# A change to a kernel

A Trainium2 kernel in raw Bass. Each change is traced through the code before it is run; then its result is given, and at the end why.

## The inputs

From the reference program:

~~~python
D_MODEL = 2048
BATCH = 1
SEQ = 256
DEPTH = 1
CHUNK = 64
Q_BLOCK = 128
ROPE_THETA = 10000.0
EPS = 1e-6
MIX_WIDTH = D_MODEL
HEAD_DIM = 128
A_WIDTH = MIX_WIDTH // 2
B_WIDTH = MIX_WIDTH - A_WIDTH
A_HEADS = A_WIDTH // HEAD_DIM
B_HEADS = B_WIDTH // HEAD_DIM
IDX_HEADS = 16
IDX_DIM = 64
TOPK_MAX = 256
SPLITS = (A_WIDTH, A_WIDTH, A_WIDTH, A_WIDTH, IDX_HEADS * IDX_DIM, IDX_DIM, IDX_HEADS,
          B_WIDTH, B_WIDTH, B_WIDTH, B_WIDTH)
N_IN = sum(SPLITS)
DEPTH_2 = 2
N_A = DEPTH_2 // 2
N_B = DEPTH_2 - N_A
POOL_WINDOWS = (2, 4, 8, 16)
N_POOL_GROUPS = len(POOL_WINDOWS)
POOL_GROUP = D_MODEL // N_POOL_GROUPS
N_DIFF_HEADS = D_MODEL // 256
DIFF_HEAD_DIM = D_MODEL // N_DIFF_HEADS // 2
V_HEAD_DIM = 2 * DIFF_HEAD_DIM
ROT_DIM = DIFF_HEAD_DIM // 4
ROPE_THETA_2 = 500000.0
D_FF = -(-8 * D_MODEL // (3 * 256)) * 256
_drawn_inputs = setup_inputs
def setup_inputs(seed=0):
    out = dict(first_inputs(seed))
    for name, value in second_inputs(seed + 1).items():
        if name != "x":
            out[name + "_2"] = value
    return out
def setup_inputs(seed=0):
    import zlib
    import numpy as np
    out = dict(_drawn_inputs(seed))
    spreads = {}
    factors = {'norm_g': 6.629,
     'q_norm_g': 8.0,
     'k_norm_g': 8.0,
     'idx_k_norm_g': 8.0,
     'hgrn_lb_logits': 8.0,
     'hgrn_norm_g': 27.035,
     'lambda_k1_2': 200.0,
     'lambda_k2_2': 200.0,
     'norm_mix_pre_2': 8.0,
     'norm_mix_post_2': 8.0,
     'norm_ffn_pre_2': 6.196,
     'norm_ffn_post_2': 8.0,
     'pool_scale_2': 6.328,
     'kv_norm_2': 8.0,
     'subln_gain_2': 38.973,
     'lambda_q1_2': 8.0}
    for name, (base, spread) in spreads.items():
        noise = np.random.default_rng([zlib.crc32(name.encode()), seed]).standard_normal(out[name].shape)
        drawn = base * np.exp(spread * noise) if base else spread * noise
        out[name] = jnp.asarray(drawn.astype(out[name].dtype))
    for name, factor in factors.items():
        out[name] = (out[name] * factor).astype(out[name].dtype)
    return out
~~~

## The kernel

This version passes the check below. Parts that the changes do not touch are left out, as marked.

~~~python
import numpy as np
import concourse.bass as bass
from concourse import mybir
F32 = mybir.dt.float32
F32R = mybir.dt.float32r
I32 = mybir.dt.int32
ALU = mybir.AluOpType
ACT = mybir.ActivationFunctionType
AX = mybir.AxisListType
P = 128
D = 2048
KT = D // P
T = 256
TT = T // P
HALF = 512
GW = 2 * HALF
SEG = 1024
# ... lines 18 to 65 left out
class Stage:
    def __init__(self, name, groups, slabs, kt, halves, width, tiles, src, lhs, cols=SLAB, direct=False):
        self.name, self.groups, self.slabs, self.kt = name, groups, slabs, kt
# ... lines 69 to 73 left out
    def bank(self, t, n):
        return TT * t + n
# ... lines 76 to 78 left out
    for st in stages:
        st.slab0, st.bank0, st.raw0 = slab, list(bank_uses), list(used)
        st.raw_per_group = [sum(1 for s in range(st.slabs) if s % RAW == r) for r in range(RAW)]
# ... lines 82 to 85 left out
        st.back = {}
# ... lines 87 to 98 left out
def build(nc, t_in, out):
# ... lines 100 to 102 left out
    def at(name, shape, kb, dtype=F32):
        return nc.alloc_sbuf_tensor_at(name, shape, dtype, offset=base + int(kb * KB))
    def sem(name):
        sems[name] = nc.alloc_semaphore(name)
        return sems[name]
    RAW0, HI0, LO0, X0, A0, G0, S0 = 0, 32, 48, 64, 80, 112, 200
# ... lines 109 to 116 left out
    qiT = at("qiT", [P, IDX_H // 2, T], A0 + 16)
    kiT = at("kiT", [P, T], A0 + 24)
    score = at("score", [P, TT, T], A0 + 25)
    keep = at("keep", [P, TT, T], A0 + 27)
    r_b = at("r_b", [P, HEADS, T], A0)
    r_k = at("r_k", [P, HEADS, T], A0 + 8)
    r_qs = at("r_qs", [P, HEADS, T], A0 + 16)
    r_e = at("r_e", [P, HEADS, T], A0 + 24)
    m_a = at("m_a", [P, TT, D], A0)
    gain_a = at("gain_a", [P, D], A0 + 16)
    q2T = at("q2T", [P, 2 * DIFF_H, T], A0)
    s2 = at("s2", [P, 4, 2, T], A0 + 16)
    w2 = at("w2", [P, 4, T], A0 + 24)
    w2T = at("w2T", [P, 4, TT, P], A0 + 28)
    g_hi = at("g_hi", [P, FT, T], G0, F32R)
# ... lines 132 to 160 left out
    mod_row = at("mod_row", [P, 4 * SEG], G0 + 48)
    m_g = at("m_g", [P, TT, D], G0)
    gain_g = at("gain_g", [P, D], G0 + 16)
    pscale = at("pscale", [P, D], G0 + 24)
    xn = at("xn", [P, TT, D], G0 + 32)
    bands = at("bands", [P, len(POOL_W), TT, T], G0 + 48)
    kv = at("kv", [P, 4, TT, GW], G0)
    q2 = at("q2", [P, TT, D], G0 + 48)
# ... lines 169 to 177 left out
    gcols = at("gcols", [P, 8, KT], S0 + 0.5)
    gated = at("gated", [P, TT, HALF], S0 + 1)
    ik2 = at("ik2", [P, TT, P], S0 + 1)
    pstat = at("pstat", [P, 5, 32], S0 + 2)
    stats = at("stats", [P, 256], S0 + 5)
    c_split2 = at("c_split2", [P, KT, 2], S0 + 6, F32R)
    c_hi, c_lo = c_split2[:, :, 0], c_split2[:, :, 1]
    ones = stats[:, 250:251]
# ... lines 186 to 189 left out
    rstd, c_col, lb_col = stats[:, 12:14], at("c_col", [P, KT], S0 + 6.3125), at("lb_col", [P, KT], S0 + 6.375)
    gs, sh = at("gs", [P, KT], S0 + 6.4375), at("sh", [P, KT], S0 + 7.5)
# ... lines 192 to 197 left out
    N_MIX, N_POOL, N_FFN0, N_KV, N_Q, N_FFN1, B_SHIFT, B_SCALE = range(8)
    acc = nc.alloc_psum_tensor("acc", [P, 4, HALF], F32)
    wk = nc.alloc_psum_tensor("wk", [P, 4, HALF], F32)
# ... lines 201 to 224 left out
    S = Stage
    st_ada = S("ada", 4, 8, 2, 2, HALF, 1, wide(ada_w, 0, 4), c_pair)
    st_in1 = S("in1", 5, 8, 2, 2, HALF, 2, wide(w_in, 0, 5), h)
# ... lines 228 to 230 left out
    st_out = S("out", 2, 8, 2, 2, HALF, 2, wide(t_in["w_out"][0]), h)
    st_pool = S("pool", 2, 2, 4, 2, HALF, 2, pool_src, h)
    st_gu = [S(f"gu{l}", FG, 8, 2, 2, HALF, 2, ffn_src(l), h) for l in range(2)]
    st_down = [S(f"down{l}", 2, FT // 2, 2, 2, HALF, 2, wide(t_in["w_ffn_down_2"][l]), gt) for l in range(2)]
    st_kv = S("kv", 4, 8, 2, 2, HALF, 2, wide(t_in["w_kv_2"]), h)
    st_q = S("q", 2, 8, 2, 2, HALF, 2, wide(t_in["w_q_2"][0]), h)
    st_o = S("o", 2, 8, 2, 2, HALF, 2, wide(t_in["w_o_2"][0]), h)
# ... lines 238 to 241 left out
    raw_landed = [sem(f"raw_landed{r}") for r in range(RAW)]
    gate_used = sem("gate_used")
    hi_made = sem("hi_made")
    slab_split = sem("slab_split")
    slab_used = sem("slab_used")
    acc_done = [sem(f"acc_done{b}") for b in range(4)]
    acc_free = [sem(f"acc_free{b}") for b in range(4)]
    consts_in, rows_in, gains_in, x_in, pos_in, bc_in, phase_in = (
        sem(n) for n in ("consts_in", "rows_in", "gains_in", "x_in", "pos_in", "bc_in", "phase_in"))
    m_gained = sem("m_gained")
    gate_b_in, pool_in, post0_in, diff_in, post1_in = (
        sem(n) for n in ("gate_b_in", "pool_in", "post0_in", "diff_in", "post1_in"))
# ... lines 254 to 261 stand in the diff
    g_turned, g_hi_made, g_ready = sem("g_turned"), sem("g_hi_made"), sem("g_ready")
    m_squares = sem("m_squares")
    prepared = sem("prepared")
    stored = sem("stored")
    lb_ready, lb_exp, gates_silu, rg_ready = sem("lb_ready"), sem("lb_exp"), sem("gates_silu"), sem("rg_ready")
    a_turned, a_out_act, a_out_vec = sem("a_turned"), sem("a_out_act"), sem("a_out_vec")
    i_scored, i_relu, i_summed = sem("i_scored"), sem("i_relu"), sem("i_summed")
    a_scored, a_masked, a_max, a_exp = sem("a_scored"), sem("a_masked"), sem("a_max"), sem("a_exp")
    a_pturned, a_pT, a_summed, a_mixed = sem("a_pturned"), sem("a_pT"), sem("a_summed"), sem("a_mixed")
    r_turned, r_act, r_forget, r_log = sem("r_turned"), sem("r_act"), sem("r_forget"), sem("r_log")
    r_d_last, r_d_mid, r_exp, r_kl_ready = sem("r_d_last"), sem("r_d_mid"), sem("r_exp"), sem("r_kl_ready")
    r_qe_ready, r_klturned, r_klout, r_scored = sem("r_qe_ready"), sem("r_klturned"), sem("r_klout"), sem("r_scored")
    r_masked, r_added, r_state, r_summed = sem("r_masked"), sem("r_added"), sem("r_state"), sem("r_summed")
    r_squared, r_mixed = sem("r_squared"), sem("r_mixed")
    k2_rotated, q2_rotated = sem("k2_rotated"), sem("q2_rotated")
    d_turned, d_out_act, d_out_vec = sem("d_turned"), sem("d_out_act"), sem("d_out_vec")
    d_scored, d_masked, d_max, d_exp = sem("d_scored"), sem("d_masked"), sem("d_max"), sem("d_exp")
    d_combined, d_wturned, d_wT, d_summed = sem("d_combined"), sem("d_wturned"), sem("d_wT"), sem("d_summed")
    d_squared, d_copied, d_normed = sem("d_squared"), sem("d_copied"), sem("d_normed")
    lam_sums, lam_exp, mix1_in, vec_drained = sem("lam_sums"), sem("lam_exp"), sem("mix1_in"), sem("vec_drained")
# ... lines 282 to 292 left out
    def free_at(st, g, t, n):
        b = st.bank(t, n)
        return acc_free[b], g + (st.bank0[b] + 2)
# ... lines 296 to 312 left out
    for st in stages:
        st.done0 = list(done)
# ... lines 315 to 352 left out
        for i, st in enumerate(stages):
# ... lines 354 to 372 left out
    def _(pe):
        pe.sem_inc(slab_used, CREDIT)
        def product(st, g, s):
            pe.wait_ge(slab_split, slab_no(st, g, s) + 1)
            slot = s % SPLIT
            if st.lhs is h:
                k_end = (2 * g + s + 1) * 4 if st is st_pool else (s + 1) * st.kt
                pe.wait_ge(h_ready, KT * turn_no[st.name] + k_end)
            if st.lhs is gt:
                pe.wait_ge(g_ready, 2 + 2 * FG * (1 + (st is st_down[1])))
            kts = KT if st.lhs is not gt else FT
            for t in range(st.tiles):
                for n in ([s] if st is st_pool else range(st.halves)):
                    b = st.bank(t, n)
                    if s == 0 or st is st_pool:
                        pe.wait_ge(acc_free[b], g + (st.bank0[b] + 1))
                    for kk in range(st.kt):
                        k = s * st.kt + kk
                        first, last = k == 0, k == kts - 1
                        if st is st_pool:
                            k, first, last = (2 * g + s) * 4 + kk, kk == 0, kk == 3
                        a = (kk if st is st_pool else kk * st.halves + n) * st.width
                        w_hi, w_lo = hi[:, slot, a:a + st.width], lo[:, slot, a:a + st.width]
                        o = acc[0:2, b, :] if st is st_ada else acc[:, b, 0:st.width]
                        if st is st_ada:
                            pe.matmul(o, st.lhs(k), w_hi, start=first, stop=False)
                            mm = pe.matmul(o, st.lhs(k), w_lo, start=False, stop=last)
                            continue
                        l_hi, l_lo = st.lhs(k, t)
                        pe.matmul(o, l_hi, w_hi, start=first, stop=False)
                        pe.matmul(o, l_hi, w_lo, start=False, stop=False)
                        mm = pe.matmul(o, l_lo, w_hi, start=False, stop=last)
                    ends_slab = (t == st.tiles - 1) and (st is st_pool or n == st.halves - 1)
                    if ends_slab:
                        mm.then_inc(slab_used, 1)
                    elif last:
                        mm.then_inc(acc_done[b], 1)
        def run(st):
            if st.groups == 1 or st is st_pool:
                for g in range(st.groups):
                    for s in range(st.slabs):
                        product(st, g, s)
            else:
                with pe.Fori(0, st.groups) as g:
                    for s in range(st.slabs):
                        product(st, g, s)
        def turner(block_of):
            def fill(i):
                for kk in range(2):
                    for t in range(TT):
                        c = kk * TT + t
# ... lines 424 to 431 stand in the diff
            for i in range(4):
                turn(i)
            product(st, 0, 0)
            turn(4)
            turn(5)
            product(st, 0, 1)
            turn(6)
            turn(7)
            for s in range(2, slabs):
                product(st, 0, s)
            if slabs == st.slabs and st.groups == 2:
                for s in range(st.slabs):
                    product(st, 1, s)
            elif slabs == st.slabs:
# ... lines 446 to 464 stand in the diff
        run(st_small)
        run(st_in2)
        pieces = [0]
        def gate_pieces(count):
            for _ in range(count):
# ... lines 470 to 477 left out
                if k == 0:
                    pe.wait_ge(acc_free[b], st_gate.bank0[b] + 1)
# ... lines 480 to 627 left out
        pe.wait_ge(xn_ready, 4)
# ... lines 629 to 637 left out
        def ffn(l):
            st = st_gu[l]
            def turn_gated(g):
                for t in range(TT):
                    pe.wait_ge(*free_at(st, g, t, 1))
                for i in range(2):
                    pe.wait_ge(g_ready, 2 * g + (2 * FG * l + i + 1))
                    for kk in range(2):
                        for t in range(TT):
                            c = 2 * i + kk
# ... lines 648 to 654 stand in the diff
                for s in range(2):
                    product(st, g + 1, s)
                turn_gated(g)
            for s in range(2, st.slabs):
# ... lines 659 to 669 stand in the diff
                pe.wait_ge(h_ready, KT * 6)
            if i == 8:
# ... lines 672 to 712 left out
        for j in range(ND + 1):
# ... lines 714 to 716 left out
                d_turns(j)
            if j >= 1:
# ... lines 719 to 725 stand in the diff
        steps = [0]
        def step(ins):
            steps[0] += 1
            ins.then_inc(act_step, 1)
            act.wait_ge(act_step, steps[0])
        def conv(st, g, s):
            r, slot = s % RAW, s % SPLIT
# ... lines 733 to 745 stand in the diff
                evac(g)
                if after:
                    conv(*after, 1)
                if post:
# ... lines 750 to 763 stand in the diff
                    src = wk[:, i % 4, kk * T:(kk + 1) * T]
                    if gain is None:
                        ins = act.activation(h_hi[:, k, :], src, ACT.Copy)
                    elif shift is None:
                        ins = act.activation(h_hi[:, k, :], src, ACT.Copy, scale=gain[:, k:k + 1])
                    else:
                        ins = act.activation(h_hi[:, k, :], src, ACT.Identity, bias=shift[:, k:k + 1],
                                             scale=gain[:, k:k + 1])
                    ins.then_inc(h_hi_made, 1)
        def squares(j):
            for t in range(TT):
                if j == 0:
                    act.wait_ge(x_in, 16 * TT)
                else:
                    act.wait_ge(x_ready, 2 * (j - 1) + t + 1)
                act.activation(xn[:, t], x[:, t], ACT.Square, accum_out=stats[:, t:t + 1]).then_inc(x_squares, 1)
        for i, (name, l) in enumerate((("norm_g", 0), ("norm_mix_pre_2", 0), ("norm_ffn_pre_2", 0), ("kv_norm_2", None),
                                       ("norm_mix_pre_2", 1), ("norm_ffn_pre_2", 1))):
            v = t_in[name] if l is None else t_in[name][l]
            act.dma_start(rows[i * KT:(i + 1) * KT, :], v.rearrange("(k p) -> k p", p=P)).then_inc(gains_in, 16)
# ... lines 784 to 788 left out
        act.activation(c_col[:], c_col[:], ACT.Silu).then_inc(c_silu, 1)
        act.wait_ge(c_silu, 1)
        act.activation(c_hi, c_col[:], ACT.Copy).then_inc(c_silu, 1)
        conv(st_ada, 0, 0)
        conv(st_ada, 0, 1)
        act.wait_ge(lb_ready, 1)
        act.activation(lb_col[:], lb_col[:], ACT.Exp).then_inc(lb_exp, 1)
# ... lines 796 to 811 stand in the diff
                    bank_wait(act, st, g, t, 0)
                    act.activation(proj[:, g + seg0, t, 0:HALF], acc[:, st.bank(t, 0), :], ACT.Copy
                                   ).then_inc(acc_free[st.bank(t, 0)], 1)
            return evac
        def small_evac(g):
            for t in range(TT):
                bank_wait(act, st_small, g, t, 0)
                act.activation(ikw[:, t, :], acc[:, st_small.bank(t, 0), 0:SMALL], ACT.Copy
# ... lines 820 to 826 stand in the diff
        run(st_in2, seg_evac(st_in2, 5))
        drain_out(1)
        act.wait_ge(seg_out, 2)
        for seg in (A_G, R_G):
            act.activation(proj[:, seg], proj[:, seg], ACT.Silu).then_inc(gates_silu, 1)
        dsts = [(qiT, 2 * b2) for b2 in range(4)] + [(None, 0)] + [(qT, 2 * hp) for hp in range(4)] + \
               [(kT, 2 * hp) for hp in range(4)]
        for i in range(0, len(dsts), 2):
# ... lines 835 to 837 left out
            act.activation(dst, wk[:, i % 4, 0:dst.shape[1]], ACT.Copy).then_inc(a_out_act, 1)
        for j in range(16):
# ... lines 840 to 844 left out
            act.activation(relu[:, j % 4, :, 0:nk], wk[:, j % 4, :].rearrange("p (e k) -> p e k", e=2)[:, :, 0:nk],
                           ACT.Relu, scale=IDX_D ** -0.5).then_inc(i_relu, 1)
# ... lines 847 to 871 left out
        for i in range(8):
# ... lines 873 to 875 left out
            act.activation(dst, wk[:, i % 4, :], ACT.Sigmoid if i < 4 else ACT.Silu).then_inc(r_act, 1)
# ... lines 877 to 882 left out
        act.activation(r_ke[:], r_e[:], ACT.Exp, scale=-1.0).then_inc(r_exp, 1)
        act.activation(r_b[:], r_b[:], ACT.Exp).then_inc(r_exp, 1)
        for i in range(4):
            t, quad = i // 2, i % 2
            act.wait_ge(r_klturned, i + 1)
            act.activation(r_klT[:, t, 4 * quad:4 * quad + 4, :].rearrange("p a d -> p (a d)"), wk[:, i, :], ACT.Copy
                           ).then_inc(r_klout, 1)
        for i in range(4):
            t, quad = i // 2, i % 2
            act.wait_ge(r_summed, i + 1)
# ... lines 893 to 902 stand in the diff
                    qt = 2 * g + n
                    if norm_no or g or i:
                        act.wait_ge(m_squares, 8 * norm_no + 4 * g + i)
                    src = acc[:, st.bank(t, n), :]
                    if st is st_pool:
                        act.wait_ge(*free_at(st, g, t, n))
                        src = m_g[:, t, qt * HALF:(qt + 1) * HALF]
                    else:
                        bank_wait(act, st, g, t, n)
                    act.activation(gated[:, t, :], src, ACT.Square,
                                   accum_out=stats[:, 16 + 4 * t + qt:17 + 4 * t + qt]).then_inc(m_squares, 1)
            return evac
        run(st_pool, m_evac(st_pool, 0))
        def ffn(l):
            st = st_gu[l]
# ... lines 918 to 950 stand in the diff
        for i in range(0, 16, 2):
            act.wait_ge(d_turned, i + 1)
            hp = i % 8
            dst = (k2T if i < 8 else q2T)[:, 2 * hp:2 * hp + 2, :].rearrange("p a t -> p (a t)")
            act.activation(dst, wk[:, i % 4, :], ACT.Copy).then_inc(d_out_act, 1)
# ... lines 956 to 970 left out
        def d_squares(j):
# ... lines 972 to 974 left out
            act.activation(gated[:, 0, 0:VD], wk[:, 3, 0:VD], ACT.Square, accum_out=ssd[:, j:j + 1]).then_inc(d_squared, 1)
        ND = TT * DIFF_H
        d_exps(0)
        for j in range(ND):
            if j + 1 < ND:
                d_exps(j + 1)
            d_wts(j)
# ... lines 982 to 990 stand in the diff
        steps, drained = [0], [0]
        def step(ins):
            steps[0] += 1
            ins.then_inc(vec_step, 1)
            vec.wait_ge(vec_step, steps[0])
        def conv(st, g, s):
            r, slot = s % RAW, s % SPLIT
# ... lines 998 to 1010 stand in the diff
                evac(g)
                if after:
                    conv(*after, 1)
                if post:
# ... lines 1015 to 1026 stand in the diff
            for _ in range(3):
# ... lines 1028 to 1035 stand in the diff
                    src = wk[:, i % 4, kk * T:(kk + 1) * T]
                    if gain is None:
                        vec.tensor_tensor(h_lo[:, k, :], src, h_hi[:, k, :], ALU.subtract).then_inc(h_ready, 1)
                    elif shift is None:
                        vec.scalar_tensor_tensor(out=h_lo[:, k, :], in0=src, scalar=gain[:, k:k + 1],
                                                 in1=h_hi[:, k, :], op0=ALU.mult, op1=ALU.subtract).then_inc(h_ready, 1)
                    else:
                        if k >= 2:
                            vec.wait_ge(h_ready, KT * j + k - 1)
# ... lines 1045 to 1053 stand in the diff
            vec.sem_inc(acc_free[b], 1)
        vec.sem_inc(g_ready, 2)
        vec.wait_ge(rows_turned, 1)
        vec.tensor_copy(c_col[:], wk[:, 1, 0:KT]).then_inc(cols_out, 1)
        step(vec.tensor_copy(lb_col[:], wk[:, 1, KT:2 * KT]))
        vec.wait_ge(c_silu, 2)
        step(vec.memset(ones, 1.0))
        vec.tensor_tensor(c_lo, c_col[:], c_hi, ALU.subtract).then_inc(c_split, 1)
# ... lines 1062 to 1083 left out
        for c in (C1, C2, C3):
            step(vec.scalar_tensor_tensor(out=A[2], in0=A[3], scalar=-c, in1=A[2], op0=ALU.mult, op1=ALU.add))
        PI = float(np.nextafter(np.float32(np.pi), np.float32(0)))
        step(vec.tensor_scalar(A[0], A[2], PI, -PI, ALU.min, ALU.max))
        step(vec.tensor_scalar(A[3], A[0], -1.0, None, ALU.mult))
# ... lines 1089 to 1103 stand in the diff
                    bank_wait(vec, st, g, t, 1)
                    vec.tensor_scalar(proj[:, g + seg0, t, HALF:SEG], acc[:, st.bank(t, 1), :], 1.0, None, ALU.mult
                                      ).then_inc(acc_free[st.bank(t, 1)], 1)
# ... lines 1107 to 1113 stand in the diff
        drain_out()
        def gate_evac(g):
            vec.wait_ge(gate_used, st_gate.slabs * (g + 1))
            for n in range(2):
# ... lines 1118 to 1120 left out
                vec.tensor_tensor(gate[:, b * HALF:(b + 1) * HALF], acc[:, b, :], gate[:, b * HALF:(b + 1) * HALF], ALU.add
                                  ).then_inc(acc_free[b], 1)
# ... lines 1123 to 1241 left out
        for i in range(4):
            t, quad = i // 2, i % 2
            for c in range(4):
                hd = 4 * quad + c
                o = proj[:, R_G, t, hd * HD:(hd + 1) * HD]
                vec.scalar_tensor_tensor(out=o, in0=acc[:, i, c * P:(c + 1) * P], scalar=rr[:, 4 * i + c:4 * i + c + 1],
# ... lines 1248 to 1254 stand in the diff
                    b = st_out.bank(t, n)
                    c = slice((2 * g + n) * HALF, (2 * g + n + 1) * HALF)
                    bank_wait(vec, st_out, g, t, n)
                    vec.tensor_tensor(gated[:, t, :], acc[:, b, :], gate[:, c], ALU.mult).then_inc(acc_free[b], 1)
                    vec.wait_ge(*free_at(st_out, g, t, n))
                    ins = vec.tensor_tensor(x[:, t, c], x[:, t, c], gated[:, t, :], ALU.add)
                    if g == 1 and n == 1:
                        ins.then_inc(x_ready, 1)
# ... lines 1263 to 1271 stand in the diff
                    b = st_pool.bank(t, n)
                    c = slice((2 * g + n) * HALF, (2 * g + n + 1) * HALF)
                    bank_wait(vec, st_pool, g, t, n)
                    vec.tensor_tensor(m_g[:, t, c], acc[:, b, :], pscale[:, c], ALU.mult).then_inc(acc_free[b], 1)
        def m_evac(st, buf, gain, gain_in, norm_no):
            def evac(g):
                for i, (t, n) in enumerate(bank_order(st)):
                    b = st.bank(t, n)
                    c = slice((2 * g + n) * HALF, (2 * g + n + 1) * HALF)
                    vec.wait_ge(m_squares, 8 * norm_no + 4 * g + i + 1)
                    if g == 0 and i == 0:
                        vec.wait_ge(gain_in, 16)
                    vec.tensor_tensor(buf[:, t, c], acc[:, b, :], gain[:, c], ALU.mult).then_inc(acc_free[b], 1)
            return evac
        def add_normed(i, m, ready=None):
            vec.wait_ge(m_squares, 8 * (i + 1))
            step(vec.tensor_reduce(stats[:, 8:10], stats[:, 16:24].rearrange("p (t q) -> p t q", t=TT), AX.X, ALU.add))
            rsqrt(stats[:, 10:12], stats[:, 8:10], D, stats[:, 4:6], stats[:, 6:8])
            if ready:
                vec.wait_ge(*ready)
            else:
# ... lines 1293 to 1340 stand in the diff
        drained[0] += 1
        vec.wait_ge(vec_drained, drained[0])
        qv = q2[:].rearrange("p t (h d) -> p t h d", d=HD)
# ... lines 1344 to 1352 left out
        vec.tensor_tensor(x2, tm[2], tm[3], ALU.add).then_inc(q2_rotated, 1)
        step(vec.tensor_tensor(lam4[:, 0:2, :], lam4[:, 0:2, :], lam4[:, 2:4, :], ALU.mult))
        vec.tensor_reduce(lam_s, lam4[:, 0:2, :], AX.X, ALU.add).then_inc(lam_sums, 1)
# ... lines 1356 to 1376 left out
        def d_combine(j):
# ... lines 1378 to 1386 left out
            vec.scalar_tensor_tensor(out=w2[:, j % 4, 0:nk], in0=s2[:, j % 4, 1, 0:nk], scalar=r[:, 1:2],
                                     in1=w2[:, j % 4, 0:nk], op0=ALU.mult, op1=ALU.add).then_inc(d_combined, 1)
# ... lines 1389 to 1402 left out
        rsqrt(dstd, ssd, VD, stats[:, 216:232], stats[:, 232:248])
        for j in range(ND):
            t, hd = j // DIFF_H, j % DIFF_H
# ... lines 1406 to 1415 stand in the diff
        steps = [0]
        def step(ins):
            steps[0] += 1
            ins.then_inc(pool_step, 1)
            pool.wait_ge(pool_step, steps[0])
        def rsqrt(n, count):
            ss, t1, t2, y = (pstat[:, i, 0:count] for i in range(4))
            step(pool.tensor_scalar(t1, ss, 1.0 / n, EPS, ALU.mult, ALU.add))
            step(pool.tensor_scalar(y.bitcast(I32), t1.bitcast(I32), -0.5, float(0x5F3759DF), ALU.mult, ALU.add))
            step(pool.tensor_scalar(t1, t1, -0.5, None, ALU.mult))
            for _ in range(3):
                step(pool.tensor_tensor(t2, y, y, ALU.mult))
                step(pool.tensor_tensor(t2, t2, t1, ALU.mult))
                step(pool.tensor_scalar(t2, t2, 1.5, None, ALU.add))
                step(pool.tensor_tensor(y, y, t2, ALU.mult))
            return y
# ... lines 1432 to 1445 left out
            pool.dma_start(dst[:], t_in["consts"][:, a:a + w]).then_inc(phase_in, 16)
        pool.dma_start(pos_i[:], t_in["positions"].rearrange("b (t p) -> p (b t)", p=P),
# ... lines 1448 to 1453 stand in the diff
        pool.wait_ge(seg_out_a, 2)
        for t in range(TT):
# ... lines 1456 to 1467 left out
        pool.drain().then_inc(prepared, 1)
# ... lines 1469 to 1546 left out
~~~

## The check

Each version is built for the chip and then run in the instruction-level simulator with its race detector on. The run must end, and the outputs must be finite and agree with the reference within bounds. A version can fail by a data race, a semaphore race, a deadlock, NaN or inf, wrong values, a read of memory that it has not written, or a refusal by the build. The simulator fills memory that was never written with NaN and refuses most reads of bytes that still belong to an earlier tile.

## Change 1, to the kernel above

~~~diff
--- before.py
+++ after.py
@@ -254,8 +254,10 @@
     vec_step, act_step, pool_step = sem("vec_step"), sem("act_step"), sem("pool_step")
     rows_turned, cols_out, c_silu, c_split = sem("rows_turned"), sem("cols_out"), sem("c_silu"), sem("c_split")
     angles_ready, tables_ready = sem("angles_ready"), sem("tables_ready")
-    row_out, mod_turned, mod_ready = sem("row_out"), sem("mod_turned"), sem("mod_ready")
+    mod_turned, mod_ready = sem("mod_turned"), sem("mod_ready")
     x_squares, xn_ready, x_ready = sem("x_squares"), sem("xn_ready"), sem("x_ready")
+    x_half = sem("x_half")
+    rstd_ready = sem("rstd_ready")
     turned, h_hi_made, h_ready = sem("turned"), sem("h_hi_made"), sem("h_ready")
     seg_out = sem("seg_out")
     seg_out_a = sem("seg_out_a")
@@ -424,8 +426,12 @@
                         ins = pe.transpose(wk[:, i % 4, c * P:(c + 1) * P], block_of(2 * i + kk, t), ident[:])
                 return ins
             return fill
-        def turn_and_start(j, fill, st, slabs):
+        def turn_and_start(j, fill, st, slabs, x_at=None):
             def turn(i):
+                if x_at and i == 0:
+                    pe.wait_ge(x_half, x_at - 2)
+                if x_at and i == 4:
+                    pe.wait_ge(x_ready, x_at)
                 if 8 * j + i >= 4:
                     pe.wait_ge(h_ready, 2 * (8 * j + i - 4) + 2)
                 fill(i).then_inc(turned, 1)
@@ -446,19 +452,35 @@
                 with pe.Fori(1, st.groups) as g:
                     for s in range(st.slabs):
                         product(st, g, s)
+        def x_block(k, t):
+            return x[:, t, k * P:(k + 1) * P]
         def xn_block(k, t):
             return xn[:, t, k * P:(k + 1) * P]
         pe.wait_ge(consts_in, 16)
         pe.wait_ge(rows_in, 16 * 2)
         pe.transpose(wk[:, 1, 0:2 * KT], rows2[:], ident[0:2 * KT, 0:2 * KT]).then_inc(rows_turned, 1)
+        pe.wait_ge(c_split, 1)
+        product(st_ada, 0, 0)
+        product(st_ada, 0, 1)
         pe.wait_ge(gains_in, 16 * 7)
         pe.transpose(wk[:, 0, 0:P], rows[:], ident[:]).then_inc(rows_turned, 1)
-        pe.wait_ge(c_split, 1)
-        run(st_ada)
-        pe.wait_ge(row_out, 1)
-        for k in range(2 * KT):
-            ins = pe.matmul(wk[:, 0, k:k + 1], mod_row[0:2, k * P:(k + 1) * P], ones[0:2], start=True, stop=True)
-        ins.then_inc(mod_turned, 1)
+        for s in range(2, st_ada.slabs):
+            product(st_ada, 0, s)
+        def mod_columns(g):
+            for k in range(GW // P):
+                ins = pe.matmul(wk[:, 3, g * (GW // P) + k:g * (GW // P) + k + 1],
+                                mod_row[0:2, g * GW + k * P:g * GW + (k + 1) * P],
+                                ones[0:2], start=True, stop=True)
+            return ins
+        for g in range(1, st_ada.groups):
+            for s in range(3):
+                product(st_ada, g, s)
+            mod_columns(g - 1)
+            for s in range(3, st_ada.slabs):
+                product(st_ada, g, s)
+        for n in range(2):
+            pe.wait_ge(*free_at(st_ada, st_ada.groups - 1, 0, n))
+        mod_columns(st_ada.groups - 1).then_inc(mod_turned, 1)
         pe.wait_ge(xn_ready, 2)
         pe.wait_ge(mod_ready, 1)
         turn_and_start(0, turner(xn_block), st_in1, 8)
@@ -648,7 +670,7 @@
                             ins = pe.transpose(wk[:, i, (kk * TT + t) * P:(kk * TT + t + 1) * P],
                                                gated[:, t, c * P:(c + 1) * P], ident[:])
                     ins.then_inc(g_turned, 1)
-            turn_and_start((3, 7)[l], turner(xn_block), st, 2)
+            turn_and_start((3, 7)[l], turner(x_block), st, 2, x_at=4 + 4 * l)
             with pe.Fori(0, FG - 1) as g:
                 for s in range(2, st.slabs):
                     product(st, g, s)
@@ -659,11 +681,9 @@
                 product(st, FG - 1, s)
             turn_gated(FG - 1)
             run(st_down[l])
-        pe.wait_ge(xn_ready, 6)
         ffn(0)
-        pe.wait_ge(xn_ready, 8)
-        turn_and_start(4, turner(xn_block), st_kv, 8)
-        turn_and_start(5, turner(xn_block), st_q, 8)
+        turn_and_start(4, turner(x_block), st_kv, 8, x_at=6)
+        turn_and_start(5, turner(x_block), st_q, 8)
         for i in range(16):
             if i == 0:
                 pe.wait_ge(k2_rotated, 1)
@@ -719,7 +739,6 @@
                 d_values(j - 1)
         pe.wait_ge(d_normed, ND)
         turn_and_start(6, turner(lambda k, t: o2[:, t, k * P:(k + 1) * P]), st_o, 8)
-        pe.wait_ge(xn_ready, 10)
         ffn(1)
     @block.scalar
     def _(act):
@@ -733,13 +752,11 @@
             act.wait_ge(raw_landed[r], landed_at(st, g, s))
             act.wait_ge(slab_used, CREDIT + slab_no(st, g, s) - st.back["split", s] + 1)
             act.activation(hi[:, slot, 0:st.cols], raw[:, r, 0:st.cols], ACT.Copy).then_inc(hi_made, 1)
-        def run(st, evac, post=None):
+        def run(st, evac, post=None, begun=False, between=None):
             ahead = 3 if post else 2
             nxt = follow.get(st.name)
-            if post:
-                conv(st, 0, 2)
-            def rest(g, after):
-                for s in range(ahead, st.slabs):
+            def rest(g, after, first=ahead):
+                for s in range(first, st.slabs):
                     conv(st, g, s)
                 if after:
                     conv(*after, 0)
@@ -750,14 +767,20 @@
                     if after and after[0] is st:
                         conv(*after, 2)
                     post(g)
-            if st.groups == 2:
-                rest(0, (st, 1))
-            elif st.groups > 1:
-                with act.Fori(0, st.groups - 1) as g:
+            first = 4 if begun else ahead
+            if st.groups > 1:
+                rest(0, (st, 1), first)
+                if between:
+                    between()
+                first = ahead
+            if st.groups > 2:
+                with act.Fori(1, st.groups - 1) as g:
                     rest(g, (st, g + 1))
-            rest(st.groups - 1, (nxt, 0) if nxt else None)
-        def split_turned(j, gain=None, shift=None):
+            rest(st.groups - 1, (nxt, 0) if nxt else None, first)
+        def split_turned(j, st, gain=None, shift=None):
             for i in range(KT // 2):
+                if i in (4, 6) and st is not st_pool:
+                    conv(st, 0, i // 2)
                 act.wait_ge(turned, 8 * j + i + 1)
                 for kk in range(2):
                     k = 2 * i + kk
@@ -796,16 +819,14 @@
         act.wait_ge(angles_ready, 1)
         act.activation(sine[:].rearrange("p t f -> p (t f)"), ang[:, 0, :], ACT.Sin).then_inc(tables_ready, 1)
         act.activation(cosine[:].rearrange("p t f -> p (t f)"), ang[:, 1, :], ACT.Sin).then_inc(tables_ready, 1)
-        squares(0)
         def ada_evac(g):
             for n in range(2):
                 bank_wait(act, st_ada, g, 0, n)
                 ins = act.activation(mod_row[0:2, bass.ds((g * 2 + n) * HALF, HALF)], acc[0:2, n, :], ACT.Copy)
                 ins.then_inc(acc_free[n], 1)
-        run(st_ada, ada_evac)
-        act.drain().then_inc(row_out, 1)
+        run(st_ada, ada_evac, between=lambda: squares(0))
         act.wait_ge(mod_ready, 1)
-        split_turned(0, gain=gs, shift=sh)
+        split_turned(0, st_in1, gain=gs, shift=sh)
         def seg_evac(st, seg0):
             def evac(g):
                 for t in range(TT):
@@ -820,7 +841,7 @@
                                ).then_inc(acc_free[st_small.bank(t, 0)], 1)
         def drain_out(n):
             act.drain().then_inc(seg_out_a, n)
-        run(st_in1, seg_evac(st_in1, 0))
+        run(st_in1, seg_evac(st_in1, 0), begun=True)
         drain_out(1)
         run(st_small, small_evac)
         drain_out(1)
@@ -893,10 +914,10 @@
             act.activation(r_sq[:, i].rearrange("p a d -> p (a d)"), acc[:, i, :], ACT.Square).then_inc(r_squared, 1)
         conv(st_out, 0, 0)
         conv(st_out, 0, 1)
-        split_turned(1)
-        run(st_out, lambda g: None)
+        split_turned(1, st_out)
+        run(st_out, lambda g: None, begun=True)
         squares(1)
-        split_turned(2, gain=gcols[:, N_POOL, :])
+        split_turned(2, st_pool, gain=gcols[:, N_POOL, :])
         def m_evac(st, norm_no):
             def evac(g):
                 for i, (t, n) in enumerate(bank_order(st)):
@@ -918,33 +939,37 @@
             def evac(g):
                 for t in range(TT):
                     bank_wait(act, st, g, t, 0)
-                    act.activation(gated[:, t, :], acc[:, st.bank(t, 0), :], ACT.Silu
-                                   ).then_inc(acc_free[st.bank(t, 0)], 1)
+                    act.activation(gated[:, t, :], acc[:, st.bank(t, 0), :], ACT.Silu,
+                                   scale=rstd[:, t:t + 1]).then_inc(acc_free[st.bank(t, 0)], 1)
             def post(g):
                 for i in range(2):
                     act.wait_ge(g_turned, 2 * g + (2 * FG * l + i + 1))
                     act.activation(g_hi[:, bass.ds(4 * g + 2 * i, 2), :].rearrange("p k t -> p (k t)"), wk[:, i, :],
                                    ACT.Copy).then_inc(g_hi_made, 1)
-            split_turned(3 if l == 0 else 7, gain=gcols[:, (N_FFN0, N_FFN1)[l], :])
-            run(st, evac, post)
+            split_turned(3 if l == 0 else 7, st, gain=gcols[:, (N_FFN0, N_FFN1)[l], :])
+            squares(2 + 2 * l)
+            act.wait_ge(x_squares, 2 * (3 + 2 * l))
+            act.wait_ge(rstd_ready, (1, 3)[l])
+            run(st, evac, post, begun=True)
             run(st_down[l], m_evac(st_down[l], 1 + 2 * l))
-        squares(2)
         ffn(0)
+        split_turned(4, st_kv, gain=gcols[:, N_KV, :])
         squares(3)
-        split_turned(4, gain=gcols[:, N_KV, :])
+        act.wait_ge(rstd_ready, 2)
         def kv_evac(g):
             for t in range(TT):
                 bank_wait(act, st_kv, g, t, 0)
-                act.activation(kv[:, g, t, 0:HALF], acc[:, st_kv.bank(t, 0), :], ACT.Copy).then_inc(acc_free[st_kv.bank(t, 0)], 1)
-        run(st_kv, kv_evac)
+                act.activation(kv[:, g, t, 0:HALF], acc[:, st_kv.bank(t, 0), :], ACT.Copy,
+                               scale=rstd[:, t:t + 1]).then_inc(acc_free[st_kv.bank(t, 0)], 1)
+        run(st_kv, kv_evac, begun=True)
         drain_out(1)
-        split_turned(5, gain=gcols[:, N_Q, :])
+        split_turned(5, st_q, gain=gcols[:, N_Q, :])
         def q_evac(g):
             for t in range(TT):
                 bank_wait(act, st_q, g, t, 0)
-                act.activation(q2[:, t, g * GW:g * GW + HALF], acc[:, st_q.bank(t, 0), :], ACT.Copy
-                               ).then_inc(acc_free[st_q.bank(t, 0)], 1)
-        run(st_q, q_evac)
+                act.activation(q2[:, t, g * GW:g * GW + HALF], acc[:, st_q.bank(t, 0), :], ACT.Copy,
+                               scale=rstd[:, t:t + 1]).then_inc(acc_free[st_q.bank(t, 0)], 1)
+        run(st_q, q_evac, begun=True)
         drain_out(1)
         act.wait_ge(lam_sums, 1)
         act.activation(lam_e[:], lam_s[:], ACT.Exp).then_inc(lam_exp, 1)
@@ -982,9 +1007,8 @@
             if j >= 1:
                 d_squares(j - 1)
         d_squares(ND - 1)
-        split_turned(6)
-        run(st_o, m_evac(st_o, 2))
-        squares(4)
+        split_turned(6, st_o)
+        run(st_o, m_evac(st_o, 2), begun=True)
         ffn(1)
     @block.vector
     def _(vec):
@@ -998,13 +1022,11 @@
             vec.wait_ge(hi_made, slab_no(st, g, s) + 1)
             vec.tensor_tensor(lo[:, slot, 0:st.cols], raw[:, r, 0:st.cols], hi[:, slot, 0:st.cols], ALU.subtract
                               ).then_inc(slab_split, 1)
-        def run(st, evac, post=None):
+        def run(st, evac, post=None, begun=False, between=None):
             ahead = 3 if post else 2
             nxt = follow.get(st.name)
-            if post:
-                conv(st, 0, 2)
-            def rest(g, after):
-                for s in range(ahead, st.slabs):
+            def rest(g, after, first=ahead):
+                for s in range(first, st.slabs):
                     conv(st, g, s)
                 if after:
                     conv(*after, 0)
@@ -1015,12 +1037,16 @@
                     if after and after[0] is st:
                         conv(*after, 2)
                     post(g)
-            if st.groups == 2:
-                rest(0, (st, 1))
-            elif st.groups > 1:
-                with vec.Fori(0, st.groups - 1) as g:
+            first = 4 if begun else ahead
+            if st.groups > 1:
+                rest(0, (st, 1), first)
+                if between:
+                    between()
+                first = ahead
+            if st.groups > 2:
+                with vec.Fori(1, st.groups - 1) as g:
                     rest(g, (st, g + 1))
-            rest(st.groups - 1, (nxt, 0) if nxt else None)
+            rest(st.groups - 1, (nxt, 0) if nxt else None, first)
         def rsqrt(y, ss, n, t1, t2):
             step(vec.tensor_scalar(t1, ss, 1.0 / n, EPS, ALU.mult, ALU.add))
             step(vec.tensor_scalar(y.bitcast(I32), t1.bitcast(I32), -0.5, float(0x5F3759DF), ALU.mult, ALU.add))
@@ -1028,8 +1054,10 @@
                 step(vec.tensor_tensor(t2, y, y, ALU.mult))
                 step(vec.scalar_tensor_tensor(out=t2, in0=t2, scalar=-0.5, in1=t1, op0=ALU.mult, op1=ALU.mult))
                 step(vec.scalar_tensor_tensor(out=y, in0=t2, scalar=1.5, in1=y, op0=ALU.add, op1=ALU.mult))
-        def split_turned(j, gain=None, shift=None):
+        def split_turned(j, st, gain=None, shift=None):
             for i in range(KT // 2):
+                if i in (4, 6) and st is not st_pool:
+                    conv(st, 0, i // 2)
                 vec.wait_ge(h_hi_made, KT * j + 2 * i + 2)
                 for kk in range(2):
                     k = 2 * i + kk
@@ -1045,9 +1073,12 @@
                         step(vec.tensor_scalar(h_raw[:, k % 2], src, gain[:, k:k + 1], shift[:, k:k + 1], ALU.mult,
                                                ALU.add))
                         vec.tensor_tensor(h_lo[:, k, :], h_raw[:, k % 2], h_hi[:, k, :], ALU.subtract).then_inc(h_ready, 1)
-        def normalize(j):
+        def row_scale(j):
             vec.wait_ge(x_squares, 2 * j + 2)
             rsqrt(rstd[:], stats[:, 0:2], D, stats[:, 4:6], stats[:, 6:8])
+            vec.sem_inc(rstd_ready, 1)
+        def normalize(j):
+            row_scale(j)
             for t in range(TT):
                 vec.tensor_scalar(xn[:, t], x[:, t], rstd[:, t:t + 1], None, ALU.mult).then_inc(xn_ready, 1)
         for b in range(4):
@@ -1089,15 +1120,14 @@
         step(vec.tensor_tensor(A[3], A[3], A[0], ALU.max))
         vec.tensor_scalar(A[1], A[3], -1.0, float(np.pi / 2), ALU.mult, ALU.add).then_inc(angles_ready, 1)
         step(vec.tensor_copy(mask_i[:], chunk_causal[:]))
-        normalize(0)
         run(st_ada, lambda g: None)
         vec.wait_ge(mod_turned, 1)
-        step(vec.tensor_tensor(sh[:], wk[:, 0, 0:KT], gcols[:, B_SHIFT, :], ALU.add))
-        step(vec.tensor_tensor(gs[:], wk[:, 0, KT:2 * KT], gcols[:, B_SCALE, :], ALU.add))
+        step(vec.tensor_tensor(sh[:], wk[:, 3, 0:KT], gcols[:, B_SHIFT, :], ALU.add))
+        step(vec.tensor_tensor(gs[:], wk[:, 3, KT:2 * KT], gcols[:, B_SCALE, :], ALU.add))
         vec.scalar_tensor_tensor(out=gs[:], in0=gs[:], scalar=1.0, in1=gcols[:, N_MIX, :], op0=ALU.add, op1=ALU.mult
                                  ).then_inc(mod_ready, 1)
         vec.wait_ge(mod_ready, 1)
-        split_turned(0, gain=gs, shift=sh)
+        split_turned(0, st_in1, gain=gs, shift=sh)
         def seg_evac(st, seg0):
             def evac(g):
                 for t in range(TT):
@@ -1107,7 +1137,7 @@
             return evac
         def drain_out(n=1):
             vec.drain().then_inc(seg_out, n)
-        run(st_in1, seg_evac(st_in1, 0))
+        run(st_in1, seg_evac(st_in1, 0), begun=True)
         drain_out()
         run(st_small, lambda g: None)
         run(st_in2, seg_evac(st_in2, 5))
@@ -1248,7 +1278,7 @@
                                          in1=o, op0=ALU.mult, op1=ALU.mult).then_inc(r_mixed, 1)
         conv(st_out, 0, 0)
         conv(st_out, 0, 1)
-        split_turned(1)
+        split_turned(1, st_out)
         def x_evac(g):
             for t in range(TT):
                 for n in range(2):
@@ -1263,9 +1293,9 @@
                         vec.wait_ge(x_ready, t + 1)
                     else:
                         step(ins)
-        run(st_out, x_evac)
+        run(st_out, x_evac, begun=True)
         normalize(1)
-        split_turned(2, gain=gcols[:, N_POOL, :])
+        split_turned(2, st_pool, gain=gcols[:, N_POOL, :])
         def pool_evac(g):
             for n in range(2):
                 for t in range(TT):
@@ -1293,48 +1323,50 @@
                 vec.drain().then_inc(vec_drained, 1)
                 drained[0] += 1
                 vec.wait_ge(vec_drained, drained[0])
-            for t in range(TT):
-                vec.scalar_tensor_tensor(out=x[:, t], in0=m[:, t], scalar=stats[:, 10 + t:11 + t], in1=x[:, t],
-                                         op0=ALU.mult, op1=ALU.add).then_inc(x_ready, 1)
+            for signal, c in ((x_half, slice(0, D // 2)), (x_ready, slice(D // 2, D))):
+                for t in range(TT):
+                    vec.scalar_tensor_tensor(out=x[:, t, c], in0=m[:, t, c], scalar=stats[:, 10 + t:11 + t],
+                                             in1=x[:, t, c], op0=ALU.mult, op1=ALU.add).then_inc(signal, 1)
         vec.wait_ge(pool_in, 48)
         run(st_pool, pool_evac)
         add_normed(0, m_g, (m_gained, 8))
-        normalize(2)
         def ffn(l):
             st = st_gu[l]
             def evac(g):
                 for t in range(TT):
                     vec.wait_ge(*free_at(st, g, t, 0))
                     bank_wait(vec, st, g, t, 1)
-                    vec.tensor_tensor(gated[:, t, :], gated[:, t, :], acc[:, st.bank(t, 1), :], ALU.mult
-                                      ).then_inc(acc_free[st.bank(t, 1)], 1)
+                    vec.scalar_tensor_tensor(out=gated[:, t, :], in0=acc[:, st.bank(t, 1), :], scalar=rstd[:, t:t + 1],
+                                             in1=gated[:, t, :], op0=ALU.mult, op1=ALU.mult).then_inc(acc_free[st.bank(t, 1)], 1)
             def post(g):
                 for i in range(2):
                     vec.wait_ge(g_hi_made, 2 * g + (2 * FG * l + i + 1))
                     k = bass.ds(4 * g + 2 * i, 2)
                     vec.tensor_tensor(g_lo[:, k, :].rearrange("p k t -> p (k t)"), wk[:, i, :],
                                       g_hi[:, k, :].rearrange("p k t -> p (k t)"), ALU.subtract).then_inc(g_ready, 1)
-            split_turned(3 if l == 0 else 7, gain=gcols[:, (N_FFN0, N_FFN1)[l], :])
-            run(st, evac, post)
+            split_turned(3 if l == 0 else 7, st, gain=gcols[:, (N_FFN0, N_FFN1)[l], :])
+            row_scale(2 + 2 * l)
+            run(st, evac, post, begun=True)
             run(st_down[l], m_evac(st_down[l], m_a, gain_a, (post0_in, post1_in)[l], 1 + 2 * l))
             add_normed(1 + 2 * l, m_a)
         ffn(0)
-        normalize(3)
-        split_turned(4, gain=gcols[:, N_KV, :])
+        split_turned(4, st_kv, gain=gcols[:, N_KV, :])
+        row_scale(3)
         def kv_evac(g):
             for t in range(TT):
                 b = st_kv.bank(t, 1)
                 bank_wait(vec, st_kv, g, t, 1)
-                vec.tensor_scalar(kv[:, g, t, HALF:GW], acc[:, b, :], 1.0, None, ALU.mult).then_inc(acc_free[b], 1)
-        run(st_kv, kv_evac)
+                vec.tensor_scalar(kv[:, g, t, HALF:GW], acc[:, b, :], rstd[:, t:t + 1], None, ALU.mult).then_inc(acc_free[b], 1)
+        run(st_kv, kv_evac, begun=True)
         drain_out()
-        split_turned(5, gain=gcols[:, N_Q, :])
+        split_turned(5, st_q, gain=gcols[:, N_Q, :])
         def q_evac(g):
             for t in range(TT):
                 b = st_q.bank(t, 1)
                 bank_wait(vec, st_q, g, t, 1)
-                vec.tensor_copy(q2[:, t, g * GW + HALF:(g + 1) * GW], acc[:, b, :]).then_inc(acc_free[b], 1)
-        run(st_q, q_evac)
+                vec.tensor_scalar(q2[:, t, g * GW + HALF:(g + 1) * GW], acc[:, b, :], rstd[:, t:t + 1], None,
+                                  ALU.mult).then_inc(acc_free[b], 1)
+        run(st_q, q_evac, begun=True)
         vec.wait_ge(diff_in, 16 * 7)
         vec.wait_ge(seg_out_a, 5)
         vec.drain().then_inc(vec_drained, 1)
@@ -1406,10 +1438,9 @@
             o = o2[:, t, hd * VD:(hd + 1) * VD]
             vec.scalar_tensor_tensor(out=o, in0=o, scalar=dstd[:, j:j + 1], in1=sub_g[:], op0=ALU.mult, op1=ALU.mult
                                      ).then_inc(d_normed, 1)
-        split_turned(6)
-        run(st_o, m_evac(st_o, m_g, gain_g, mix1_in, 2))
+        split_turned(6, st_o)
+        run(st_o, m_evac(st_o, m_g, gain_g, mix1_in, 2), begun=True)
         add_normed(2, m_g)
-        normalize(4)
         ffn(1)
     @block.gpsimd
     def _(pool):
@@ -1448,6 +1479,11 @@
                        allow_slow_non_contiguous=True).then_inc(pos_in, 16)
         for name, dst in (("q_norm_g", qn_g), ("k_norm_g", kn_g), ("idx_k_norm_g", ik_g), ("hgrn_norm_g", rn_g)):
             pool.dma_start(dst[:], t_in[name][0:1, :].to_broadcast([P, dst.shape[1]])).then_inc(bc_in, 16)
+        pool.wait_ge(x_squares, 2)
+        step(pool.tensor_copy(pstat[:, 0, 0:2], stats[:, 0:2]))
+        y = rsqrt(D, 2)
+        for t in range(TT):
+            pool.tensor_tensor(xn[:, t], x[:, t], y[:, t:t + 1].to_broadcast([P, D]), ALU.mult).then_inc(xn_ready, 1)
         pool.wait_ge(tables_ready, 2)
         pool.wait_ge(bc_in, 64)
         pool.wait_ge(seg_out, 1)
~~~

### Trace

1. The hunks, in order:
   - Semaphores: `row_out` goes; `x_half` and `rstd_ready` come.
   - PE `turn_and_start` gains `x_at` waits, and `x_block` reads `x`.
   - PE start: the `rows` transpose moves behind two ada products; ada is unrolled; `mod_columns` writes wk bank 3 instead of 0.
   - PE ffn/kv/q transpose `x`; the waits `xn_ready` 6, 8 and 10 go.
   - ACT and vector `run`: group 0 is peeled, with `begun` and `between`; `split_turned` calls `conv(st,0,2)` and `conv(st,0,3)`.
   - ACT: `squares(0)` moves inside ada; `squares(2..4)` follow the splits; the evacuations scale by `rstd`.
   - Vector: `row_scale` is split from `normalize`; `add_normed` works in halves; the evacuations scale by `rstd`.
   - Pool: the first normalisation, through `pstat` into `xn`.

2. Does `mod_columns(g-1)` read `mod_row` before ACT has written it, now that the drain and `row_out` are gone? Each `mod_row` write carries `ins.then_inc(acc_free[n], 1)`. The PE's `product(st_ada, g, 0)` waits `acc_free[b]` at g+bank0+1. With bank0 = 0 and the initial increment of 1, g=1 needs 2, reached after evacuation 0, and g=3 needs 4. The tail uses `free_at` for g=3: 3+0+2 = 5 = 1+4 evacuations. Closed on both banks.

3. Columns: `GW // P` = 8, so four groups fill wk[:, 3, 0:32]. Vector reads 0:16 as shift and 16:32 as scale, the old layout. The `start=True` matmuls clear only bits of bank 3, and the Trainium skill's PSUM page says data stays, so earlier columns survive. The open ada sums sit in acc banks 0 and 1, another zero region. Turn 3 rewrites wk bank 3 only after `mod_ready`, which follows both reads.

4. Could moving the second `rows` transpose hang? The PE waits `c_split` 1, then `slab_split` 1 and 2. ACT converts ada slabs 0 and 1 before `lb_ready`. Vector's matching converts and its wait on the second `rows_turned` lie in left-out lines 1062 to 1083, so their order cannot be read. Nothing printed makes a cycle.

5. `run` conversions. Ada (not begun): group 0 converts 2..7, then `conv(st,1,0)`, evacuation, `conv(st,1,1)`; `between` calls `squares(0)`; Fori covers 1 and 2; the last is 3. A begun stage converts 2 and 3 in `split_turned` and then 4..7. With `post`, slab 2 of the next group is converted before `post`, and `first` returns to 3. `st_pool` has two slabs, skips the early converts and is not begun. No slab is missed or doubled.

6. Can the early converts deadlock? The hi area is 16 KiB (32 to 48) and a slab is 2·2·512·4 = 8 KiB, hence two slots. `conv(st,0,2)` at i=4 needs slab 0 used. The PE does turns 0..3 and then product 0, needing h_ready of only 2 tiles; ACT and vector have processed i=0..3 by then. Turns 4 and 5 follow, then product 1 (4 tiles), which frees the slot for `conv(st,0,3)` at i=6. Turn 7 waits for h_ready of turn 3. The order is consistent on three engines.

7. `x_half` and `x_ready`. `x_ready` is 2 after st_out and then grows by 2 per `add_normed`; `x_half` is 2, 4, 6, 8. ffn(0) has x_at 4: x_half 2 and x_ready 4. kv: 4 and 6. ffn(1): 6 and 8. Turns 0..3 read k=0..7, columns 0..1023, exactly the first half; turn 4 starts at column 1024. Stage q needs no new wait. ACT's `squares(2)` waits x_ready 3 and 4; it follows `split_turned`, whose `turned` waits come from a PE that waited on both. Closed.

8. Scratch `xn` lies at G0+32..48, and `g_hi` is 44·256·4 = 44 KiB from G0, so they overlap. ACT waits `x_squares` 6 (10 for l=1) before `run`, so its own `g_hi` writes come after; vector's `row_scale` waits the same count before any `g_lo`. On the way back, `squares(3)` runs after turns of stage 4, which follow the down products on the PE. kv ends at G0+32 and q2 begins at G0+48.

9. `rstd_ready` counts: `normalize(1)` calls `row_scale(1)`, so the value is 1 already before pool. `row_scale(2)` makes 2, (3) makes 3, (4) makes 4. ACT waits 1, 2 and 3 for ffn(0), kv and ffn(1): each is one short. Is `rstd` then read stale? ACT reads it only in an evacuation, after `bank_wait` on the completed group. That group needs PE products of slabs 4..7, which wait `slab_split`. Vector converts those in `run(..., begun=True)`, after `row_scale`, whose last `step` awaits completion. So the chain `rstd` → `slab_split` → PE → bank completion → ACT orders every first read. The weak wait is redundant, and one engine alone increments it.

10. Overwriting `rstd`: `row_scale(3)` follows vector's `free_at` waits on ACT's ffn(0) evacuations. `row_scale(4)` follows `seg_out_a` 5, a drain after q. kv and q share one `x`, so one `rstd` serves both.

11. Arithmetic: stage output partitions are tokens, so a row scale commutes with the product. Silu gets `scale=rstd` before the function, and the up half is multiplied once. Operands are legal: one PSUM tensor input, SBUF scalar and SBUF `gated`; ACT takes a [P,1] scale.

12. Pool: it waits `x_squares` 2, so both scratch writes and `x_in` precede it. It touches SBUF only; each `rsqrt` link is stepped, and the copy precedes the read of `pstat` row 0. `pstat` overlaps `gated`, whose first printed use is far later, behind `xn_ready` 2 and the PE. Its two `xn_ready` increments precede vector's two through PE, h_ready and st_out, so thresholds 2 and 4 are unambiguous. The total is now 4; a left-out wait above 4 would hang, but the printed ones are gone.

13. Forecast: no printed fault survives. The riskiest new access is ACT's read of `rstd` behind a threshold one too low, closed by vector's later `slab_split` increments and `bank_wait`. Remaining doubt lies in left-out waits on `rows_turned` and `xn_ready`. A pass is expected.

Verdict before the run: it passes the check (chance of passing: 77 in 100).

### Result

The version failed with a data race.

~~~text
RaceCondition: Single-core race (core 0)
WRITE(h_hi_53) without proper synchronization with prior op READ(m_a_65) which is DVE instruction #710, but this WRITE is only synchronized with DVE instructions through #709.
Prior Instruction I-11384 : DVE TensorScalarPtr out=[dt.float32@x_52_set+1024:[[4096, 128], [1, 1024]]] in=[dt.float32@m_a_65_set+1024:[[4096, 128], [1, 1024]], dt.float32@stats_121_set+10:[[256, 128], [1, 1]], dt.float32@x_52_set+1024:[[4096, 128], [1, 1024]]] op0=AluOpType.mult reverse0=False op1=AluOpType.add reverse1=False apply_transpose=False is_tensor_scalar_addr=False is_scalar_tensor_tensor=True is_tensor_tensor_scan=False negate_second_output=False  update:S[x_ready]++1
Current Instruction I-9209 : ACT Activation wait:S[turned]>=35 out=[dt.float32r@h_hi_53_set+1024:[[4096, 128], [1, 256]]] in=[dt.float32@wk_set+1024:[[2048, 128], [1, 256]], 0, dt.float32@gcols_117_set+52:[[128, 128], [1, 1]], 0] func=ActivationFunctionType.Copy  update:S[h_hi_made]++1
~~~

## Trying a fix

The current instruction is ACT's copy in `split_turned(4, st_kv, ...)`: `turned` 35 = 8·4+2+1, `h_hi` offset 1024 = 4·256, hence k=4. The prior one is the `add_normed(1, m_a)` update of `x`, t=0, columns 1024 up, signalled by `x_ready`. The message shows that `h_hi` shares bytes with `m_a`; its placement is left out, likely `A0`, so k=4..7 cover that half row. The change let turns 0..3 start at `x_half`, which covers only DVE #708 and #709; #710 still reads. On this layout a repair must order k=4 after #710, whose increment makes `x_ready` 2+2+1 = 5. Turn 4 already waits for 6. A wait on ACT keeps every early turn. The other `x_at` stages, ffn(0) and ffn(1), follow `m_g` at `G0`, so likely need none.

~~~diff
--- before.py
+++ after.py
@@ -782,4 +782,6 @@
                 if i in (4, 6) and st is not st_pool:
                     conv(st, 0, i // 2)
+                if st is st_kv and i == 2:
+                    act.wait_ge(x_ready, 5)
                 act.wait_ge(turned, 8 * j + i + 1)
                 for kk in range(2):
~~~

Tiles k=4..7 are now written after #710 completes; k=0..3 overlay a first half that `x_half` already covers, and k=8 up follows `x_ready` 6. Vector reaches the fifth increment without needing stage 4's splits, so no cycle arises, and the sixth comes from the same engine in order. Remaining risk is a later fault that this race hid, in left-out waits or overlays after the kv stage. Chance of passing: 77 in 100.

The patched version passed the check.

The pass confirms that ordering the split from k=4 after the fifth `x_ready` increment is enough in the simulator; the patched version was not run on a chip. The patch cures the fault and keeps all four early turns; only ACT's split of turns 2 and 3 may wait. The placement of `h_hi` at `A0` remained a guess at a left-out line. The `rstd_ready` thresholds 1, 2 and 3 could become 2, 3 and 4, but nothing printed requires it.

## Why change 1 failed

The rule is write-after-read across engines: bytes that two buffers share may be written through the second only after the last read of those bytes through the first, and a semaphore orders only the instructions up to the increment it counts. It comes from the message and the code. In the passing kernel `pe.wait_ge(xn_ready, 8)` stood behind `normalize(3)`, `squares(3)` and whole-row `x_ready`, so no turn of this stage began while `m_a` was read.

The Trainium skill's architecture page calls unsynchronised access by independent engines a real hazard; corruption on a chip is possible, timing-dependent, not run.

The trace in hindsight. Step 7 went wrong. It said "Turns 0..3 read k=0..7, columns 0..1023, exactly the first half" and closed. It checked the data that `x_half` announces, and assumed that the early start releases nothing else. It never asked what the split that follows a turn overwrites, or which reads the removed `xn_ready` 8 wait had protected.

The printed layout pointed to it. During ffn, `x` takes 64 to 80 and `g_hi` takes 44 of the 88 KiB from `G0`; with an equal `g_lo`, likely but not printed, that region is full. The two 16 KiB halves of `h` then fit only the 32 KiB at `A0`, where `m_a` lies.

Step 13 ranked the `rstd` threshold as the riskiest access; that one is harmless, as step 9 shows. The other two early starts, j=3 and j=7, follow `add_normed` on `m_g` at `G0`, so on that layout this overlap is absent there, and the patched version passed without a wait for them.

To carry over. When a consumer is released after part of a producer's work, list what the consumer and the work that follows it overwrite. Check that the rest of the producer's work no longer touches those bytes, aliased buffers included, or that each such write waits for it.
